# A change to a kernel

A Trainium2 kernel in raw Bass. Each change is traced through the code before it is run; then its result is given, and at the end why.

## The inputs

From the reference program:

~~~python
D_MODEL = 1024
BATCH = 1
SEQ = 512
DEPTH = 2
EPS = 1e-6
HEAD_DIM = 64
BRANCH_W = 512
N_BRANCH = 4
HG_HEADS = 8
HG_DK = 64
HG_DV = 64
HG_CHUNK = 64
MLA_HEADS = 8
MLA_Q_RANK = 256
MLA_KV_RANK = 128
MLA_NOPE = 64
MLA_ROPE = 32
MLA_V = 64
ROPE_BASE = 10000.0
MAX_POS_OFFSET = 4096
DIFF_HEADS = 4
DIFF_QK = 64
DIFF_V = 128
SWA_Q_HEADS = 8
SWA_KV_HEADS = 2
SWA_WINDOW = 128
Q_BLOCK = 128
N_EXPERTS = 16
N_GROUPS = 4
TOP_K = 2
D_FF_EXPERT = 256
IN_SPLITS = (
    HG_HEADS * HG_DK, HG_HEADS * HG_DK, HG_HEADS * HG_DV, HG_HEADS * HG_DV,
    MLA_Q_RANK, MLA_KV_RANK, MLA_ROPE,
    DIFF_HEADS * 2 * DIFF_QK, DIFF_HEADS * 2 * DIFF_QK, DIFF_HEADS * DIFF_V,
    SWA_Q_HEADS * HEAD_DIM, SWA_KV_HEADS * HEAD_DIM, SWA_KV_HEADS * HEAD_DIM,
    N_BRANCH * D_MODEL,
)
N_IN = sum(IN_SPLITS)
SPLIT_POINTS = tuple(sum(IN_SPLITS[:i + 1]) for i in range(len(IN_SPLITS) - 1))
kernel_name = 'hybrid_gated_hgrn2_mla_diff_swa_moe'
~~~

The reference program's inputs, by name, type and shape:

~~~text
x: float32 [1, 512, 1024]
c: float32 [1, 1024]
positions: int32 [1, 512]
ada_w: float32 [2, 1024, 6144]
ada_b: float32 [2, 6144]
norm_mix: float32 [2, 1024]
norm_ffn: float32 [2, 1024]
w_in: float32 [2, 1024, 8864]
hg_lb_logits: float32 [2, 512]
hg_onorm: float32 [2, 64]
mla_q_norm: float32 [2, 256]
mla_kv_norm: float32 [2, 128]
mla_w_uq: float32 [2, 256, 768]
mla_w_ukv: float32 [2, 128, 1024]
mla_qk_norm: float32 [2, 2, 96]
diff_qk_norm: float32 [2, 2, 64]
diff_lam: float32 [2, 4, 64]
diff_onorm: float32 [2, 128]
swa_qk_norm: float32 [2, 2, 64]
swa_sinks: float32 [2, 8]
w_branch: float32 [2, 4, 512, 1024]
w_out: float32 [2, 1024, 1024]
router_w: float32 [1024, 16]
router_bias: float32 [16]
moe_w_gate: float32 [2, 16, 1024, 256]
moe_w_up: float32 [2, 16, 1024, 256]
moe_w_down: float32 [2, 16, 256, 1024]
~~~

## The kernel

This version passes the check below. Parts that the changes do not touch are left out, as marked.

~~~python
import math
from contextlib import ExitStack, contextmanager
import numpy as np
import concourse.bass as bass
from concourse import mybir
from concourse.alu_op_type import AluOpType as ALU
F32, F32R, I32 = mybir.dt.float32, mybir.dt.float32r, mybir.dt.int32
ACT = mybir.ActivationFunctionType
AX = mybir.AxisListType.X
P = 128
D, S, DEPTH = 1024, 512, 2
NT, NC = S // P, D // P
# ... lines 13 to 22 left out
RING = 4
# ... lines 24 to 49 left out
NCOLP = 6 * NC + 2 * NC
PRIMED = "emptied handed slot_used sq_used qk_used attn_used tile_used added params_used qs_ready split_used x_ready".split()
class Program:
    def __init__(self, eng, name, rate):
        self.eng, self.name, self.rate = eng, name, rate
        self.count, self.frames = {}, []
    def value(self, kind, sem, less=0):
# ... lines 57 to 59 left out
        for loop, i, before in self.frames:
# ... lines 61 to 69 left out
    def mark(self, sem, n=1):
        key = "seen", sem.name
        self.count[key] = self.count.get(key, 0) + n
    def next(self, sem, n=1):
        self.mark(sem, n)
        return self.value("seen", sem)
    def so_far(self, sem):
        return self.value("seen", sem)
    def gives(self, sem, n=1):
        key = "sent", sem.name
        self.count[key] = self.count.get(key, 0) + n
        return n
    def given(self, sem, less=0):
        return self.value("sent", sem, less)
# ... lines 84 to 177 left out
def param_count(l):
    return 48 + 16 * len(ROWS) + (32 if l == 0 else 0)
# ... lines 180 to 183 left out
def build(nc, a, out, rate):
    with ExitStack() as ctx:
# ... lines 186 to 193 left out
        X = sb("X", NC, S)
        H = sb("H", NC, S)
        M16 = sb("M16", 4096)
        Y = sb("Y", NB, NT, S)
# ... lines 198 to 201 left out
        SQKV = sb("SQKV", NT, 768)
        SC = sb("SC", 6, S)
        ident = sb("ident", P)
        ones = sb("ones", P)
# ... lines 206 to 210 left out
        pcols = sb("pcols", P)
        colT = sb("colT", NCOLP)
        mod = sb("mod", 6 * NC)
# ... lines 214 to 251 left out
        weigh = sb("weigh", 2, NT)
# ... lines 253 to 260 left out
        ps = ctx.enter_context(nc.psum_tensor("ps", [P, 8, 512], F32))
        def signal(name):
            return ctx.enter_context(nc.semaphore(name))
        def signals(name, n=2):
            return [signal(f"{name}{i}") for i in range(n)]
        filled, emptied, handed = (signals(n, 8) for n in ("filled", "emptied", "handed"))
        slot_loaded, slot_used = (signals(n, RING) for n in ("slot_loaded", "slot_used"))
        (sq_ready, sq_used, d_ready, e_ready, qs_ready, ks_ready, qk_used, attn_used, tile_used,
         added, split_used, high_ready, split_ready) = (signals(n) for n in (
             "sq_ready", "sq_used", "d_ready", "e_ready", "qs_ready", "ks_ready", "qk_used",
             "attn_used", "tile_used", "added", "split_used", "high_ready", "split_ready"))
        place_loaded, over_loaded = signals("place_loaded", SLOTS), signals("over_loaded", AHEAD)
# ... lines 273 to 281 stand in the diff
        (inputs_loaded, seteven_loaded, params_loaded, out_stored) = (signal(n) for n in (
            "inputs_loaded", "seteven_loaded", "params_loaded", "out_stored"))
        gates_stored, gates_loaded = signals("gates_stored"), signals("gates_loaded")
        vector_step, scalar_step, pool_step = (
            signal(n) for n in ("vector_step", "scalar_step", "pool_step"))
        (constants_ready, setup_ready, tables_ready, gates_done, gates_copied, gates_ready,
         gates_used, stage_done, x_spilled, x_back, even_loaded, odd_loaded,
         params_used, lamsum_ready, lamexp_ready, h_ready, decay_step, log_ready,
# ... lines 290 to 296 stand in the diff
             "params_used", "lamsum_ready", "lamexp_ready", "h_ready",
             "decay_step", "log_ready", "k_ready",
# ... lines 299 to 305 stand in the diff
        x_dram = nc.dram_tensor("x_cols", (P, NC * S), F32).ap()
        y_dram = nc.dram_tensor("y_rows", (2 * S, D), F32).ap()
        block = ctx.enter_context(nc.Block())
# ... lines 309 to 311 left out
        def bank(b, n=512):
            return ps[:, b, 0:n]
        def bank3(b, k, n):
            return ps[:, b, 0:k * n].rearrange("p (k n) -> p k n", k=k)
        def tt(t):
            return slice(t * P, (t + 1) * P)
        def heads(ap, n):
            return ap.rearrange("p (h d) -> p h d", h=n)
        def flat(ap):
            return ap.rearrange("p a b -> p (a b)")
# ... lines 322 to 325 left out
        def half(ap, j, a):
# ... lines 327 to 341 left out
        sqkv = flat(SQKV[:, :, :])
# ... lines 343 to 348 left out
        sc = flat(SC[:, :, :])
# ... lines 350 to 390 left out
        where_both = sc[:, 2 * S:2 * S + 4 * NT * BLOCKS].rearrange("p (f n b) -> p f n b", f=2, b=BLOCKS)
        place_of, whole = heads(sc[:, 5 * S:5 * S + 2 * NT * NE], 2), heads(sc[:, 5 * S + 128:5 * S + 320], 3)
        over = sc[:, 5 * S + 320:5 * S + 320 + EXTRA * NE]
        iota_i = nc.alloc_sbuf_tensor_at("iota_i", [P, P], I32, offset=place["SC"])
        gated = [sc[:, i * S:i * S + FF] for i in range(2)]
        hidden = [sc[:, i * S + FF:(i + 1) * S] for i in range(2)]
        hidden_T = heads(sc[:, 4 * S:4 * S + FF], 2)
        y_rows = flat(CM[:, :, :])[:, 0:D], spare[:, 0:D]
        y_two = [heads(flat(Y[:, t]), 2) for t in range(NT)]
# ... lines 400 to 405 stand in the diff
            return SQKV[:, t, 0:512].rearrange("p (a g d) -> p g a d", a=4, g=2)[:, u]
        def norm_of(step, t):
            if step == "hg_norm":
                return hgO[:, t], SC[:, 0], HEADS, HD
            if step == "c_norm":
                w, at = ((QR, 0), (KVR, QR))[t]
                return CM[:, :, at:at + w], sc[:, 0:NT * w], NT, w
            if step == "up":
                return qk_tile[t % 2], sc[:, 0:1536], 2 * HEADS, QKD
# ... lines 415 to 420 left out
        def _(eng):
            p = Program(eng, "sp", rate)
            def alone():
                eng.sem_inc(waited, 1)
# ... lines 425 to 454 left out
            def rows_of_ada(l, section, i, to, sem):
                w = layer("ada_w", l).rearrange("(k p) n -> p k n", p=P)
                eng.dma_start(heads(to, 2), w[:, 2 * i:2 * i + 2, bass.ds(section * D, D)]).then_inc(sem, p.gives(sem, 16))
            def row_load(l, i):
                rows_of_ada(l, 1, i, late_ada[i], row_loaded[i])
            def params(l):
                eng.wait_ge(params_used, p.so_far(params_used))
# ... lines 462 to 482 left out
            for l in range(DEPTH):
# ... lines 484 to 493 left out
                def late(i):
                    for u in range(2):
                        w = layer("ada_w", l).rearrange("(k p) n -> p k n", p=P)
                        eng.dma_start(heads(late_ada[i % 2 * 2 + u], NC),
                                      w[:, :, bass.ds(4 * D + (2 * i + u) * 256, 256)]).then_inc(
                            (even_loaded, odd_loaded)[i % 2], p.gives((even_loaded, odd_loaded)[i % 2], 16))
                FIRST = dict(hf="hf", hq="hq", hi="hi", hg="hg", cq="cq", ckv="ckv", c="dq", d="sq", gate="gate")
                for key in RING_ORDER:
# ... lines 502 to 510 left out
                    if kind == "ada":
                        if i >= RING:
                            ada_load(l, key)
                    elif kind == "branch":
                        if i >= 4:
                            eng.wait_ge(gates_used, p.next(gates_used))
# ... lines 517 to 523 stand in the diff
                        if i == 3:
                            for n in range(2):
                                eng.wait_ge(gates_stored[n], p.given(gates_stored[n]))
                                alone()
# ... lines 528 to 567 left out
                for t in range(NT):
                    eng.wait_ge(h_copied, p.next(h_copied, 2))
                    alone()
                    eng.dma_start(hd[:, t], h_tok[t]).then_inc(h_stored, p.gives(h_stored, 16))
                for b, m in RELEASES:
                    p.mark(expert_used)
                    if b + AHEAD < BLOCKS and SEQ[b + AHEAD] < NE:
                        eng.wait_ge(expert_used, p.so_far(expert_used))
                        alone()
                        expert(b + AHEAD, m)
                if l + 1 < DEPTH:
                    done_at = p.so_far(expert_used) - len(RELEASES) + 1
                    for i in range(RING - 1):
                        eng.wait_ge(expert_used, done_at + last_use({j: at for at, j in slot_ring.items()}[
# ... lines 582 to 602 left out
        def _(eng):
# ... lines 604 to 606 left out
            def alone():
                eng.sem_inc(waited, 1)
            owed = []
            def later(sem):
                owed.append(sem)
            def free(b):
                eng.wait_ge(emptied[b], p.so_far(emptied[b]))
                eng.wait_ge(handed[b], p.so_far(handed[b]))
            def mm(o, lhsT, rhs, start=True, stop=True, last=False, transpose=False):
                if transpose:
                    ins = nc.tensor.transpose(o, lhsT, rhs)
                else:
                    ins = nc.tensor.matmul(o, lhsT, rhs, start=start, stop=stop)
                if owed and not last:
                    ins.then_inc(owed[0], p.gives(owed.pop(0)))
                return ins
            def turn(o, src, k=P, last=False):
                return mm(o, src, ident[0:k, 0:k], last=last, transpose=True)
# ... lines 625 to 627 left out
            def warm(n, b):
                free(b)
                for _ in range(n):
                    mm(bank(b, 2 * P), ident[:, :], flat(lmask[:, 0:2]))
# ... lines 632 to 645 left out
            def product(b, w, m, ready=None):
                for k in range(NC):
                    if ready is not None:
                        eng.wait_ge(act_ready, ready[k])
# ... lines 650 to 653 left out
            def tokens(key, n=256, banks=(0, 2, 1, 3), order=range(NT)):
# ... lines 655 to 662 left out
                for sem in used:
                    later(sem)
            def features(key, banks, ready=None):
# ... lines 666 to 677 left out
                for sem in used:
                    later(sem)
            def gates(kind, n, units):
# ... lines 681 to 686 left out
                for at in range(lo, hi):
# ... lines 688 to 695 left out
                    if k == NC - 1:
                        ins.then_inc(gates_done, p.gives(gates_done))
                        if c % 2:
                            for sem in used:
                                later(sem)
            eng.wait_ge(ident_ready, p.next(ident_ready))
            eng.wait_ge(inputs_loaded, p.next(inputs_loaded, 64))
            for c in range(NC):
                b = 2 + c % 2
                free(b)
                for t in range(NT):
                    last = t == NT - 1
                    ins = turn(ps[:, b, tt(t)], xin[:, t, tt(c)], last=last)
                    if last:
                        ins.then_inc(filled[b], p.gives(filled[b]))
# ... lines 711 to 716 stand in the diff
                eng.wait_ge(sq_ready[c % 2], p.next(sq_ready[c % 2]))
                ins = mm(bank(2), ones[:, :], SC[:, c % 2], c == 0, c == NC - 1, last=True)
                if c == NC - 1:
                    ins.then_inc(filled[2], p.gives(filled[2]))
                    p.mark(handed[2])
                    later(sq_used[c % 2])
                else:
                    ins.then_inc(sq_used[c % 2], p.gives(sq_used[c % 2]))
            def y_turn(src, br):
                for t in range(NT):
# ... lines 727 to 730 left out
                    else:
                        eng.wait_ge(emptied[t % 2], p.so_far(emptied[t % 2]))
# ... lines 733 to 893 left out
            def section(b, s=0):
                free(b)
                eng.wait_ge(summed, p.next(summed))
                for m in range(NC):
                    last = m == NC - 1
                    ins = mm(ps[:, b, m:m + 1], acc[s][:, tt(m)], ones[:, 0:1], last=last)
                    if last:
                        ins.then_inc(filled[b], p.gives(filled[b]))
                        p.mark(emptied[b])
            def mod_part(n, ks=range(2)):
                w = heads(late_ada[n], 2)
                if ks[0] == 0:
                    if n == 0:
                        free(7)
                        free(6)
                    eng.wait_ge(row_loaded[n], p.next(row_loaded[n], 16))
                for k in ks:
                    c = 2 * n + k
                    for half in range(2):
                        b, last = 7 - half, c == NC - 1
                        ins = mm(ps[0:1, b, :], cact[:, c:c + 1], w[:, k, half * 512:(half + 1) * 512], c == 0, last,
                                 last=last)
                        if last:
                            ins.then_inc(filled[b], p.gives(filled[b]))
                            p.mark(emptied[b])
            def row_section(b):
                free(b)
                for half in range(2):
                    eng.wait_ge(emptied[7 - half], p.so_far(emptied[7 - half]))
                    for m in range(4 * half, 4 * half + 4):
                        last = m == NC - 1
                        ins = mm(ps[:, b, m:m + 1], mod_row[:, tt(m)], ones[0:1, 0:1], last=last)
                        if last:
                            ins.then_inc(filled[b], p.gives(filled[b]))
                            p.mark(emptied[b])
            def do(step, i):
# ... lines 930 to 961 left out
                elif step == "swa_turn":
                    eng.wait_ge(gained, p.next(gained, 4))
                    for t in range(NT):
# ... lines 965 to 972 left out
                        turn(ps[:, 3, 0:P], SQKV[:, t, 512:640], last=True).then_inc(
# ... lines 974 to 986 left out
            mod_part(0)
            mod_part(1)
            free(2)
            eng.wait_ge(summed, p.next(summed))
            for t in range(NT):
                ins = mm(ps[:, 2, tt(t)], ones[:, :], diag[:, tt(t)], last=t == NT - 1)
            ins.then_inc(filled[2], p.gives(filled[2]))
            p.mark(handed[2])
# ... lines 995 to 1012 stand in the diff
                    features(("hf", u), (0, 1), ready if u == 0 else None)
                for u in range(2):
                    features(("hq", u), ((2, 3), (6, 7))[u])
# ... lines 1016 to 1021 left out
                warm(6, 5)
# ... lines 1023 to 1034 left out
                for b in (2, 3):
                    eng.wait_ge(emptied[b], p.so_far(emptied[b]))
# ... lines 1037 to 1053 left out
                for u in range(4):
# ... lines 1055 to 1062 left out
                    for sem in used:
                        later(sem)
# ... lines 1065 to 1129 left out
                def gate_up(j):
                    i = j % 2
                    eng.wait_ge(act_ready, p.next(act_ready, 6))
                    if j >= 2:
                        eng.wait_ge(hidden_ready[i], p.so_far(hidden_ready[i]))
# ... lines 1135 to 1143 left out
                def hidden_turn(j):
                    i = j % 2
                    eng.wait_ge(hidden_ready[i], p.so_far(hidden_ready[i]))
                    if j:
                        eng.wait_ge(hidden_copied, p.so_far(hidden_copied))
                    for k in range(2):
                        ins = turn(ps[:, 3, tt(k)], hidden[i][:, k::2], last=k == 1)
                    ins.then_inc(hidden_turned, p.gives(hidden_turned))
                    p.mark(hidden_copied)
                def down(j):
                    s = (3 * j + 2) % SLOTS
                    w = heads(experts[s], 2)
                    eng.wait_ge(hidden_copied, p.so_far(hidden_copied))
                    if SEQ[j] < NE:
                        eng.wait_ge(place_loaded[s], p.next(place_loaded[s], 16))
                    for f in range(2):
                        if j:
                            eng.wait_ge(y_ready[f], p.so_far(y_ready[f]))
# ... lines 1162 to 1164 left out
                        ins.then_inc(down_done[f], p.gives(down_done[f]))
# ... lines 1166 to 1174 left out
                    if j:
                        down(j - 1)
                    if j < BLOCKS:
                        hidden_turn(j)
# ... lines 1179 to 1205 stand in the diff
            for t in range(NT):
                for f in range(2):
                    free(f)
                    for k in range(4):
                        last = k == 3
                        ins = turn(ps[:, f, tt(k)], X[:, 4 * f + k, tt(t)], last=last)
# ... lines 1212 to 1215 left out
        def _(eng):
            p = Program(eng, "act", rate)
            def split_high(key, parts=None):
                j, n = ring_place(l, key)
                i, m = split_place(l, key)
                size, at = split_size(key), 0
                if parts is None or parts == 0:
                    eng.wait_ge(slot_loaded[j], 64 * (n + 1))
                    eng.wait_ge(split_used[i], m + 1)
                if parts is not None:
                    size, at = SLOT // 4, SLOT // 4 * parts
                act(high[i][:, at:at + size], ring[:, j, at:at + size], ACT.Copy).then_inc(
                    high_ready[i], p.gives(high_ready[i], 4 if parts is None else 1))
            def acts_high(src, dst, after=None):
                for x, y in zip(src, dst):
                    if after is not None:
                        eng.wait_ge(after, p.next(after))
                    act(y, x, ACT.Copy).then_inc(act_high, p.gives(act_high))
# ... lines 1234 to 1247 left out
            for c in range(NC):
                b = 2 + c % 2
                eng.wait_ge(filled[b], p.next(filled[b]))
                act(X[:, c], bank(b), ACT.Copy).then_inc(emptied[b], p.gives(emptied[b]))
# ... lines 1252 to 1255 left out
            for t in range(NT):
                act(flat(H[:, 2 * t:2 * t + 2]), xin[:, t], ACT.Square, accum_out=ssq[:, t:t + 1]).then_inc(
                    squares_ready, p.gives(squares_ready))
            eng.wait_ge(setup_ready, p.next(setup_ready))
            act(lbw[:, 1], lbw[:, 1], ACT.Exp, scale=-1.0).then_inc(scalar_step, p.gives(scalar_step))
# ... lines 1261 to 1272 left out
            def feature_norm(ready=False):
                for c in range(NC):
                    i = c % 2
                    if ready:
                        if c == 2:
                            split_high(("out", 3))
                        eng.wait_ge(handed[i], p.next(handed[i]))
                    eng.wait_ge(sq_used[i], p.so_far(sq_used[i]))
                    p.mark(sq_used[i])
                    act(SC[:, i], X[:, c], ACT.Square).then_inc(sq_ready[i], p.gives(sq_ready[i]))
                mean_root()
            def mean_root():
                eng.wait_ge(filled[2], p.next(filled[2]))
                act(SC[:, 2], bank(2), ACT.Ln, scale=1.0 / D, bias=consts[:, 0:1]).then_inc(
                    scalar_step, p.gives(scalar_step))
                eng.wait_ge(scalar_step, p.given(scalar_step))
                act(SC[:, 2], SC[:, 2], ACT.Exp, scale=-0.5).then_inc(handed[2], p.gives(handed[2]))
# ... lines 1290 to 1348 left out
            def do(step_, i):
# ... lines 1350 to 1362 left out
                elif step_ == "c_turn":
                    for t in range(NT):
                        b = 2 + t % 2
                        eng.wait_ge(filled[b], p.next(filled[b]))
                        act(cT[:, 0:3, tt(t)], bank3(b, 3, P), ACT.Copy).then_inc(
                            emptied[b], p.gives(emptied[b]))
                elif step_ == "up":
                    qk = heads(qk_tile[i % 2], 2 * HEADS)
                    eng.wait_ge(tile_used[i % 2], p.so_far(tile_used[i % 2]))
                    p.mark(tile_used[i % 2])
                    for f in range(2):
                        eng.wait_ge(filled[6 + f], p.next(filled[6 + f]))
                        kv = bank3(6 + f, 4, P)
                        act(qk[:, HEADS + 4 * f:HEADS + 4 * f + 4, 0:NOPE], kv[:, :, 0:NOPE], ACT.Copy).then_inc(
                            scalar_step, p.gives(scalar_step))
                        eng.wait_ge(scalar_step, p.given(scalar_step))
                        act(heads(mlaV[:, i, f * 256:(f + 1) * 256], 4), kv[:, :, NOPE:], ACT.Copy).then_inc(
# ... lines 1380 to 1382 left out
                elif step_ == "turn":
                    for f in range(4):
# ... lines 1385 to 1389 left out
                        act(dst, bank3(b, 4, P)[0:QKD], ACT.Copy).then_inc(sem, p.gives(sem))
                elif step_ == "dif_turn":
                    for t in range(NT):
                        for f in range(2):
                            eng.wait_ge(filled[2 + f], p.next(filled[2 + f]))
                            act((difQ, difK)[f][:, :, tt(t)], bank3(2 + f, 4, P), ACT.Copy).then_inc(
                                emptied[2 + f], p.gives(emptied[2 + f]))
                elif step_ == "swa_turn":
                    for t in range(NT):
                        eng.wait_ge(filled[2], p.next(filled[2]))
                        act(swaQ[:, :, tt(t)], bank3(2, 4, P), ACT.Copy).then_inc(
                            emptied[2], p.gives(emptied[2]))
                        eng.wait_ge(filled[3], p.next(filled[3]))
                        act(swaK[:, tt(t)], bank(3, P), ACT.Copy).then_inc(emptied[3], p.gives(emptied[3]))
                elif step_ == "sweep":
                    sweep(i)
                if (step_, i) in AFTER:
                    split_high(AFTER[step_, i])
            for l in range(DEPTH):
                if l == 0:
                    mean_root()
                    eng.dma_start(x_dram, flat(X[:, :, :])).then_inc(x_spilled, p.gives(x_spilled, 16))
                    eng.wait_ge(setup_ready, p.next(setup_ready))
                    act(sinT[:, :, :], angk[:, 0], ACT.Sin).then_inc(tables_ready, p.gives(tables_ready))
                    act(cosT[:, :, :], angk[:, 1], ACT.Sin).then_inc(tables_ready, p.gives(tables_ready))
# ... lines 1415 to 1425 stand in the diff
                eng.wait_ge(x_spilled, p.given(x_spilled))
                shift(0, H_hi, act_high)
                for u in range(2):
                    split_high(("hq", u))
                L, fb, kf = flat(hgO), flat(hgB), flat(hgK)
# ... lines 1431 to 1433 left out
                act(L, L, ACT.Exp, scale=-1.0).then_inc(scalar_step, p.gives(scalar_step))
# ... lines 1435 to 1442 left out
                act(L, L, ACT.Exp, scale=-1.0).then_inc(scalar_step, p.gives(scalar_step))
# ... lines 1444 to 1446 left out
                for c in range(4):
                    b = (2, 3, 6, 7)[c]
                    eng.wait_ge(filled[b], p.next(filled[b]))
                    act(hgQ[:, c], bank(b), ACT.Silu).then_inc(emptied[b], p.gives(emptied[b]))
# ... lines 1451 to 1453 left out
                for u in range(2):
                    for t in range(NT):
                        b = 2 + t % 2
                        eng.wait_ge(filled[b], p.next(filled[b]))
                        act(TM[:, t, 512 + u * 256:512 + (u + 1) * 256], bank(b, 256), ACT.Silu).then_inc(
# ... lines 1459 to 1469 left out
                for pr in range(4):
                    for j in range(9):
# ... lines 1472 to 1478 left out
                        else:
                            eng.wait_ge(ks_ready[i], p.so_far(ks_ready[i]))
                            eng.wait_ge(qs_ready[i], p.so_far(qs_ready[i]))
                            act(hgE[i], hgB[:, pr], ACT.Exp).then_inc(e_ready[i], p.gives(e_ready[i]))
                        if j == 3:
# ... lines 1484 to 1486 left out
                            act(KdT[pr % 2], bank3(2, 4, P), ACT.Copy).then_inc(emptied[2], p.gives(emptied[2]))
# ... lines 1488 to 1531 left out
                def token_rows(t):
                    for f in range(2):
                        eng.wait_ge(filled[2 + f], p.next(filled[2 + f]))
                        act(h_tok[t][:, f * 512:(f + 1) * 512], bank(2 + f), ACT.Copy).then_inc(
# ... lines 1536 to 1538 left out
                act(rt[:, 0], bank(7, NT * NE), ACT.Copy).then_inc(handed[7], p.gives(handed[7]))
                for t in range(1, NT):
                    token_rows(t)
                def turn_copy(j):
                    for f in range(2):
                        eng.wait_ge(turned[f], p.next(turned[f]))
                        act(rows_hi[j % 2][:, 4 * f:4 * f + 4], bank3((2, 0)[f], 4, P), ACT.Copy).then_inc(
                            act_high, p.gives(act_high))
                def pair_high(j):
# ... lines 1548 to 1553 left out
                    for q in range(4):
                        act(piece(pair_hi[j % 2], q), piece(pair_w[j % AHEAD], q), ACT.Copy).then_inc(
# ... lines 1556 to 1562 left out
                for j in range(BLOCKS + 1):
# ... lines 1564 to 1566 left out
                    if j < BLOCKS:
                        eng.wait_ge(gate_up_done[i], p.next(gate_up_done[i]))
                        act(gated[i], ps[:, 4 + i, 0:FF], ACT.Silu).then_inc(silu_ready, p.gives(silu_ready))
                    if j + 1 < BLOCKS:
                        turn_copy(j + 1)
                    if j:
                        k = (j - 1) % 2
                        eng.wait_ge(down_done[0], p.next(down_done[0]))
                        if j >= 3:
                            eng.wait_ge(y_stored[k], p.next(y_stored[k], 16))
                        act(y_rows[k][:, 0:512], bank(6), ACT.Copy).then_inc(y_ready[0], p.gives(y_ready[0]))
                    if j < BLOCKS:
                        eng.wait_ge(hidden_turned, p.next(hidden_turned))
# ... lines 1580 to 1592 stand in the diff
                    out_stored, p.gives(out_stored, 16))
            eng.wait_ge(out_stored, p.given(out_stored))
        @block.vector
        def _(eng):
            p = Program(eng, "dve", rate)
            def acts_low(src, dst, hi):
                for x, y, h in zip(src, dst, hi):
                    eng.wait_ge(act_high, p.next(act_high))
                    v.tensor_tensor(y, x, h.bitcast(F32), ALU.subtract).then_inc(act_ready, p.gives(act_ready))
            def ada(section, u, s=0, ks=range(NC), l=None):
# ... lines 1603 to 1608 left out
                if u == 2 and ks[-1] == NC - 1:
                    for j, n in places:
                        eng.wait_ge(slot_used[j], n + 2)
                    v.tensor_copy(done[:, s:s + 1], acc[s][:, 0:1]).then_inc(summed, p.gives(summed))
            def ada_late(i, ks):
# ... lines 1614 to 1618 left out
                if ks[-1] == NC - 1 and i % 2:
                        eng.wait_ge(vector_step, p.given(vector_step))
                        v.tensor_copy(done[:, 0:1], acc[0][:, 0:1]).then_inc(summed, p.gives(summed))
# ... lines 1622 to 1636 left out
            def split_low(key, parts=None):
                j = ring_place(l, key)[0]
                i, m = split_place(l, key)
                size, at = split_size(key), 0
                if parts is not None:
                    size, at = SLOT // 4, SLOT // 4 * parts
                eng.wait_ge(high_ready[i], 4 * m + (4 if parts is None else parts + 1))
                ins = v.tensor_tensor(low[j][:, at:at + size], ring[:, j, at:at + size],
                                      high[i][:, at:at + size].bitcast(F32), ALU.subtract)
                if parts is None or parts == 3:
                    ins.then_inc(split_ready[i], p.gives(split_ready[i]))
            def section(b, s):
                eng.wait_ge(filled[b], p.next(filled[b]))
                v.tensor_tensor(mod[:, bass.ds(s, NC)], bank(b, NC), colT[:, bass.ds(s, NC)], ALU.add).then_inc(
                    emptied[b], p.gives(emptied[b]))
# ... lines 1652 to 1656 left out
            def alone():
                eng.sem_inc(waited, 1)
# ... lines 1659 to 1738 left out
            def feature_norm(scale_at, norm_at, low=False):
                v.scalar_tensor_tensor(out=gain[:, :], in0=mod[:, scale_at:scale_at + NC], scalar=1.0,
                                            in1=colT[:, norm_at:norm_at + NC], op0=ALU.add, op1=ALU.mult).then_inc(
                    vector_step, p.gives(vector_step))
                eng.wait_ge(vector_step, p.given(vector_step))
                for c in range(NC):
                    v.scalar_tensor_tensor(out=H[:, c], in0=X[:, c], scalar=gain[:, c:c + 1], in1=SC[:, 2],
                                           op0=ALU.mult, op1=ALU.mult).then_inc(scaled, p.gives(scaled))
                    if low and c:
                        h_low(c - 1)
                if low:
                    h_low(NC - 1)
# ... lines 1751 to 1869 left out
            def do(step_, i):
# ... lines 1871 to 1887 left out
                elif step_ == "up":
                    qk = heads(qk_tile[i % 2], 2 * HEADS)
                    eng.wait_ge(tile_used[i % 2], p.so_far(tile_used[i % 2]))
# ... lines 1891 to 1895 left out
                    for f in range(2):
                        eng.wait_ge(filled[f], p.next(filled[f]))
                        v.tensor_copy(qk_tile[i % 2][:, f * 384:(f + 1) * 384], bank(f, 384)).then_inc(
# ... lines 1899 to 1904 left out
                elif step_ == "section":
                    section(4, i * NC)
                elif step_ == "sweep":
                    sweep(i)
                if (step_, i) in AFTER:
# ... lines 1910 to 1918 stand in the diff
                v.tensor_copy(lbc[:, :], pick(lbt[:, :, :], l)).then_inc(vector_step, p.gives(vector_step))
# ... lines 1920 to 1930 stand in the diff
                fb = hgB
                for c in range(4):
                    eng.wait_ge(filled[c % 2], p.next(filled[c % 2]))
                    v.tensor_copy(fb[:, c], bank(c % 2)).then_inc(emptied[c % 2], p.gives(emptied[c % 2]))
                    if c == 1:
                        split_low(("hq", 0))
                eng.wait_ge(emptied[0], p.given(emptied[0]))
                eng.wait_ge(emptied[1], p.given(emptied[1]))
                v.tensor_scalar(flat(hgK), flat(fb), -1.0, 0.0, ALU.mult, ALU.min).then_inc(
# ... lines 1940 to 1950 left out
                v.tensor_tensor(flat(fb), flat(fb), flat(hgO), ALU.subtract).then_inc(
# ... lines 1952 to 1957 left out
                v.memset(flat(DQK[:, 0:2]), 0.0).then_inc(vector_step, p.gives(vector_step))
                v.memset(DQK[:, 3], 0.0).then_inc(vector_step, p.gives(vector_step))
                v.memset(flat(Y[:, 0, 2:4]), 0.0).then_inc(vector_step, p.gives(vector_step))
# ... lines 1961 to 2189 left out
                def add_mixed(t):
                    eng.wait_ge(mixed_turned[t % 2], p.next(mixed_turned[t % 2]))
                    for c in range(NC):
                        ins = v.scalar_tensor_tensor(out=X[:, c, tt(t)], in0=ps[:, 4 * (t % 2) + c // 4, tt(c % 4)],
                                                     scalar=mod[:, 5 * NC + c:5 * NC + c + 1], in1=X[:, c, tt(t)],
                                                     op0=ALU.mult, op1=ALU.add)
                    sem = x_ready if t == NT - 1 else mixed_used
                    ins.then_inc(sem, p.gives(sem))
# ... lines 2198 to 2277 left out
                v.tensor_copy(over_i[:, :], over_e[:, 0]).then_inc(routed, p.gives(routed))
# ... lines 2279 to 2283 left out
                v.tensor_copy(find_i[:, :], find[:, 1]).then_inc(routed, p.gives(routed))
                def turn_low(j):
                    for f in range(2):
                        at = slice(4 * f, 4 * f + 4)
                        eng.wait_ge(act_high, p.next(act_high))
# ... lines 2289 to 2291 left out
                def pair_low(j):
                    for q in range(4):
                        eng.wait_ge(act_high, p.next(act_high))
# ... lines 2295 to 2299 left out
                for j in range(BLOCKS + 1):
# ... lines 2301 to 2303 left out
                    if j < BLOCKS:
                        eng.wait_ge(silu_ready, p.next(silu_ready))
# ... lines 2306 to 2309 left out
                    if j:
                        k = (j - 1) % 2
                        eng.wait_ge(down_done[1], p.next(down_done[1]))
# ... lines 2313 to 2331 stand in the diff
                    eng.wait_ge(filled[f], p.next(filled[f]))
                    v.tensor_copy(xin[:, t, f * 512:(f + 1) * 512], bank(f)).then_inc(
                        (emptied, handed)[f][f], p.gives((emptied, handed)[f][f]))
        @block.gpsimd
        def _(eng):
# ... lines 2337 to 2339 left out
            def alone():
                eng.sem_inc(waited, 1)
# ... lines 2342 to 2345 left out
            eng.memset(ident[:, :], 0.0).then_inc(pool_step, p.gives(pool_step))
# ... lines 2347 to 2349 left out
            eng.memset(ones[:, :], 1.0).then_inc(pool_step, p.gives(pool_step))
# ... lines 2351 to 2377 left out
            eng.iota(wrow_i[:, :], pattern=[[NE * P, DEPTH]], base=0, channel_multiplier=1).then_inc(
# ... lines 2379 to 2500 left out
~~~

## The check

Each version is built for the chip and then run in the instruction-level simulator with its race detector on. The run must end, and the outputs must be finite and agree with the reference within bounds. A version can fail by a data race, a semaphore race, a deadlock, NaN or inf, wrong values, a read of memory that it has not written, or a refusal by the build. The simulator fills memory that was never written with NaN and refuses most reads of bytes that still belong to an earlier tile.

## Change 1, to the kernel above

~~~diff
--- before.py
+++ after.py
@@ -273,9 +273,9 @@
         row_loaded = [place_loaded[s] for s in ROW_PLACES]
         early_loaded = [place_loaded[s] for s in EARLY_PLACES]
         (rows_gathered, rows_used, turned, gate_up_done, hidden_ready, down_done,
-         y_ready, y_stored, mixed, mixed_turned) = (signals(n) for n in (
+         y_ready, y_stored, mixed_turned) = (signals(n) for n in (
              "rows_gathered", "rows_used", "turned", "gate_up_done", "hidden_ready",
-             "down_done", "y_ready", "y_stored", "mixed", "mixed_turned"))
+             "down_done", "y_ready", "y_stored", "mixed_turned"))
         y_loaded, lifted = signals("y_loaded", NT), signals("lifted")
         c_loaded = signal("c_loaded")
         ident_ready = signal("ident_ready")
@@ -290,7 +290,7 @@
          k_ready, b_ready, qin_ready, edec_ready, squares_ready,
          sums_ready, rms_ready, gained, rowmax_ready, probs_ready, x_ready,
          h_copied, h_stored,
-         routed, expert_used, silu_ready, hidden_turned, hidden_copied, first_scaled, mixed_used,
+         routed, expert_used, silu_ready, hidden_turned, hidden_copied, diag_ready, mods_filled, mixed_used,
          scaled, summed, act_high, act_ready) = (signal(n) for n in (
              "constants_ready", "setup_ready", "tables_ready", "gates_done", "gates_copied",
              "gates_ready", "gates_used", "stage_done", "x_spilled", "x_back", "even_loaded", "odd_loaded",
@@ -299,7 +299,7 @@
              "b_ready", "qin_ready", "edec_ready", "squares_ready", "sums_ready", "rms_ready",
              "gained", "rowmax_ready", "probs_ready", "x_ready",
              "h_copied", "h_stored", "routed", "expert_used", "silu_ready", "hidden_turned",
-             "hidden_copied", "first_scaled", "mixed_used", "scaled", "summed", "act_high", "act_ready"))
+             "hidden_copied", "diag_ready", "mods_filled", "mixed_used", "scaled", "summed", "act_high", "act_ready"))
         waited = signal("waited")
         h_dram = nc.dram_tensor("h_rows", (S, D), F32).ap()
         gate_dram = nc.dram_tensor("gate_logits", (GATES // 4, P, 4, S), F32).ap()
@@ -400,6 +400,9 @@
         acc = spare[:, 0:D], sc[:, 4 * S:]
         mod_row = spare[0:1, 0:D]
         diag = sc[:, 2 * S:3 * S]
+        weigh_diag = sqkv[:, D:2 * D].rearrange("p (r t s) -> p r t s", r=2, t=NT)
+        x_tile = [heads(sc[:, i * D:(i + 1) * D], NC) for i in range(2)]
+        x_spill = x_dram.rearrange("p (c s) -> p c s", c=NC)
         def swa_cols(t, u):
             if u == 2:
                 return SQKV[:, t, 512:768]
@@ -517,7 +520,7 @@
                             alone()
                             gate_load(i - 2)
                         if i == 4:
-                            eng.wait_ge(x_spilled, p.next(x_spilled, 16))
+                            eng.wait_ge(x_spilled, p.next(x_spilled, 64 if l else 16))
                             alone()
                             eng.dma_start(flat(X[:, :, :]), x_dram).then_inc(x_back, p.gives(x_back, 16))
                         load(key, branch(i), l)
@@ -711,6 +714,27 @@
                         p.mark(emptied[b])
             eng.wait_ge(constants_ready, p.next(constants_ready))
             eng.wait_ge(tables_ready, p.next(tables_ready))
+            def tile_square_sum(t):
+                if t == 0:
+                    free(2)
+                eng.wait_ge(sq_ready[t % 2], p.next(sq_ready[t % 2]))
+                for c in range(NC):
+                    ins = mm(ps[:, 2, tt(t)], ones[:, :], x_tile[t % 2][:, c], c == 0, c == NC - 1, last=c == NC - 1)
+                if t == NT - 1:
+                    ins.then_inc(filled[2], p.gives(filled[2]))
+                    p.mark(handed[2])
+                    later(sq_used[t % 2])
+                else:
+                    ins.then_inc(sq_used[t % 2], p.gives(sq_used[t % 2]))
+            def next_mods():
+                eng.wait_ge(summed, p.next(summed))
+                for m in range(NC):
+                    mm(ps[:, 3, NCOLP + m:NCOLP + m + 1], acc[1][:, tt(m)], ones[:, 0:1])
+                for half in range(2):
+                    eng.wait_ge(emptied[7 - half], p.so_far(emptied[7 - half]))
+                for m in range(NC):
+                    ins = mm(ps[:, 3, NCOLP + NC + m:NCOLP + NC + m + 1], mod_row[:, tt(m)], ones[0:1, 0:1], last=m == NC - 1)
+                ins.then_inc(mods_filled, p.gives(mods_filled))
             def square_sum(c):
                 if c == 0:
                     free(2)
@@ -995,18 +1019,15 @@
             mod_part(2)
             mod_part(3)
             for l in range(DEPTH):
-                free(0)
-                eng.wait_ge(params_loaded, p.next(params_loaded, param_count(l)))
-                alone()
-                turn(ps[:, 0, 0:NCOLP], pcols[0:NCOLP, :], k=NCOLP, last=True).then_inc(
-                    filled[0], p.gives(filled[0]))
-                p.mark(emptied[0])
-                if l:
-                    for c in range(NC):
-                        square_sum(c)
-                    warm(3, 5)
-                row_section(0)
-                section(1, 1)
+                if l == 0:
+                    free(0)
+                    eng.wait_ge(params_loaded, p.next(params_loaded, param_count(l)))
+                    alone()
+                    turn(ps[:, 0, 0:NCOLP], pcols[0:NCOLP, :], k=NCOLP, last=True).then_inc(
+                        filled[0], p.gives(filled[0]))
+                    p.mark(emptied[0])
+                    row_section(0)
+                    section(1, 1)
                 warm(5, 5)
                 ready = [p.next(h_ready) for _ in range(NC)]
                 for u in range(2):
@@ -1179,27 +1200,38 @@
                 for f in range(2):
                     eng.wait_ge(y_ready[f], p.so_far(y_ready[f]))
                     alone()
+                eng.wait_ge(diag_ready, p.next(diag_ready))
                 if l + 1 < DEPTH:
                     for i in ROW_PLACES:
                         p.mark(place_loaded[i], loads(i))
-                    mod_part(0)
-                    mod_part(1)
+                    for n in range(RING):
+                        mod_part(n)
+                    eng.wait_ge(params_loaded, p.next(params_loaded, param_count(l + 1)))
+                    alone()
+                    turn(ps[:, 3, 0:NCOLP], pcols[0:NCOLP, :], k=NCOLP)
+                else:
+                    warm(20, 2)
                 for t in range(NT):
-                    warm(((20, 2, 2, 2), (6, 0, 0, 0))[l + 1 < DEPTH][t], 2)
-                    if l + 1 < DEPTH and t:
-                        mod_part(*((2, (0, 1)), (3, (0,)), (3, (1,)))[t - 1])
-                    eng.wait_ge(mixed[t % 2], p.next(mixed[t % 2]))
+                    if l + 1 == DEPTH and t:
+                        warm(2, 2)
+                    eng.wait_ge(y_loaded[t], p.next(y_loaded[t], 16))
                     if t >= 2:
                         eng.wait_ge(mixed_used, p.next(mixed_used))
-                    for f in range(2):
-                        b = 4 * (t % 2) + f
-                        for k in range(4):
-                            c = 4 * f + k
-                            ins = turn(ps[:, b, tt(k)], y_two[t][:, 1, tt(c)], last=f == 1 and k == 3)
+                    for c in range(NC):
+                        for r in range(2):
+                            ins = mm(ps[:, 4 * (t % 2) + c // 4, tt(c % 4)], y_two[t][:, r, tt(c)], weigh_diag[:, r, t],
+                                     r == 0, r == 1, last=(c, r) == (NC - 1, 1))
                     ins.then_inc(mixed_turned[t % 2], p.gives(mixed_turned[t % 2]))
+                    if l + 1 < DEPTH and t == 2:
+                        tile_square_sum(0)
                 p.mark(mixed_used)
                 p.mark(x_ready)
-                warm(4, 2)
+                if l + 1 < DEPTH:
+                    next_mods()
+                    for t in range(1, NT):
+                        tile_square_sum(t)
+                else:
+                    warm(4, 2)
                 eng.wait_ge(x_ready, p.so_far(x_ready))
                 alone()
                 settle()
@@ -1415,11 +1447,18 @@
                     row_copy()
                 else:
                     exp_and_ln()
-                    eng.wait_ge(x_ready, p.so_far(x_ready))
-                    eng.dma_start(x_dram, flat(X[:, :, :])).then_inc(x_spilled, p.gives(x_spilled, 16))
                     row_copy()
-                    feature_norm()
-                for u in range(2):
+                    for t in range(NT):
+                        sem, i = x_ready if t == NT - 1 else mixed_used, t % 2
+                        eng.wait_ge(sem, p.next(sem))
+                        eng.wait_ge(sq_used[i], p.so_far(sq_used[i]))
+                        p.mark(sq_used[i])
+                        act(x_tile[i], X[:, :, tt(t)], ACT.Square).then_inc(sq_ready[i], p.gives(sq_ready[i]))
+                        eng.dma_start(x_spill[:, :, tt(t)], X[:, :, tt(t)]).then_inc(x_spilled, p.gives(x_spilled, 16))
+                        if t == NT - 2:
+                            split_high(("hf", 0))
+                    mean_root()
+                for u in range(1 if l else 0, 2):
                     split_high(("hf", u))
                 if l == 0:
                     exp_and_ln()
@@ -1580,13 +1619,9 @@
                         act(hidden_T, bank3(3, 2, P), ACT.Copy).then_inc(hidden_copied, p.gives(hidden_copied))
                 for k in range(2):
                     p.mark(y_stored[k], 16)
-                eng.wait_ge(routed, p.next(routed, 2))
-                p.mark(routed, 3)
-                for t in range(NT):
-                    eng.wait_ge(y_loaded[t], p.next(y_loaded[t], 16))
-                    act(y_two[t][:, 0], y_two[t][:, 0], ACT.Copy, scale=weigh[:, 0, t:t + 1]).then_inc(
-                        first_scaled, p.gives(first_scaled))
-                p.mark(x_ready)
+                if l + 1 < DEPTH:
+                    eng.wait_ge(y_stored[1], p.so_far(y_stored[1]))
+                p.mark(routed, 5)
             for t in range(NT):
                 eng.wait_ge(handed[1], p.next(handed[1]))
                 eng.dma_start(out.rearrange("b (t p) d -> p (b t) d", p=P)[:, t], xin[:, t]).then_inc(
@@ -1910,9 +1945,17 @@
                     split_low(AFTER[step_, i])
             for l in range(DEPTH):
                 at_layer = l
-                eng.wait_ge(filled[0], p.next(filled[0]))
-                v.tensor_copy(colT[:, :], bank(0, NCOLP)).then_inc(emptied[0], p.gives(emptied[0]))
-                eng.wait_ge(emptied[0], p.given(emptied[0]))
+                if l == 0:
+                    eng.wait_ge(filled[0], p.next(filled[0]))
+                    v.tensor_copy(colT[:, :], bank(0, NCOLP)).then_inc(emptied[0], p.gives(emptied[0]))
+                    eng.wait_ge(emptied[0], p.given(emptied[0]))
+                else:
+                    split_low(("hf", 0))
+                    eng.wait_ge(mods_filled, p.next(mods_filled))
+                    v.tensor_copy(colT[:, :], bank(3, NCOLP)).then_inc(vector_step, p.gives(vector_step))
+                    eng.wait_ge(vector_step, p.given(vector_step))
+                    v.tensor_tensor(mod[:, 0:2 * NC], ps[:, 3, NCOLP:NCOLP + 2 * NC], colT[:, 0:2 * NC], ALU.add).then_inc(
+                        vector_step, p.gives(vector_step))
                 eng.wait_ge(params_loaded, p.next(params_loaded, param_count(l)))
                 v.tensor_copy(lic[:, :], pick(litab[:, :, :], l)).then_inc(vector_step, p.gives(vector_step))
                 eng.wait_ge(vector_step, p.given(vector_step))
@@ -1920,11 +1963,12 @@
                 eng.wait_ge(vector_step, p.given(vector_step))
                 p.mark(filled[6])
                 p.mark(filled[7])
-                split_low(("hf", 0))
-                for s in (1, 0):
-                    section(1 - s, s * NC)
-                for b in range(2):
-                    eng.wait_ge(emptied[b], p.given(emptied[b]))
+                if l == 0:
+                    split_low(("hf", 0))
+                    for s in (1, 0):
+                        section(1 - s, s * NC)
+                    for b in range(2):
+                        eng.wait_ge(emptied[b], p.given(emptied[b]))
                 eng.wait_ge(handed[2], p.next(handed[2]))
                 feature_norm(NC, 48, low=True)
                 split_low(("hf", 1))
@@ -2313,19 +2357,20 @@
                         if j >= 3:
                             eng.wait_ge(y_stored[k], p.next(y_stored[k], 16))
                         v.tensor_copy(y_rows[k][:, 512:1024], bank(1)).then_inc(y_ready[1], p.gives(y_ready[1]))
+                    if j == 1:
+                        eng.wait_ge(h_stored, p.next(h_stored, 16 * NT))
+                        eng.wait_ge(routed, p.given(routed))
+                        for t in range(NT):
+                            for r in range(2):
+                                ins = v.tensor_scalar(weigh_diag[:, r, t], ident[:, :], weigh[:, r, t:t + 1], None, ALU.mult)
+                        ins.then_inc(diag_ready, p.gives(diag_ready))
                 for k in range(2):
                     p.mark(y_stored[k], 16)
                 if l + 1 < DEPTH:
                     for u in (0, 2):
                         ada(0, u, 1, l=l + 1)
                 for t in range(NT):
-                    eng.wait_ge(first_scaled, p.next(first_scaled))
-                    v.scalar_tensor_tensor(out=y_two[t][:, 1], in0=y_two[t][:, 1], scalar=weigh[:, 1, t:t + 1],
-                                           in1=y_two[t][:, 0], op0=ALU.mult, op1=ALU.add).then_inc(
-                        mixed[t % 2], p.gives(mixed[t % 2]))
-                    if t:
-                        add_mixed(t - 1)
-                add_mixed(NT - 1)
+                    add_mixed(t)
                 eng.wait_ge(x_ready, p.given(x_ready))
             for t in range(NT):
                 for f in range(2):
~~~

### Trace

1. Hunks in order.
- Semaphores: `mixed` and `first_scaled` go; `diag_ready` and `mods_filled` come.
- New views: `weigh_diag` (SQKV columns 1024 to 2047), `x_tile` (SC columns 0 to 2047), `x_spill`.
- SP: the `x_spilled` wait adds 64 for `l` = 1.
- PE: `tile_square_sum` (bank 2, `sq_ready`, `sq_used`) and `next_mods` (bank 3, `summed`, `mods_filled`).
- PE layer head: transpose, `row_section` and `section` for layer 0 only.
- PE layer tail: four `mod_part` on banks 6 and 7, `colT` transpose into bank 3, mixing by matmul into banks 0, 1, 4, 5.
- ACT head: per-tile squares and spills; `split_high(("hf", 0))` moves.
- ACT tail: scaling of `y_two` goes; a `y_stored[1]` wait comes.
- DVE head: reads `colT` and `mod` from bank 3; `split_low(("hf", 0))` moves.
- DVE tail: writes `weigh_diag` at `j == 1`; `add_mixed` alone.

2. `x_spilled`. ACT gives 16 in layer 0 and 4 × 16 in layer 1, total 80. SP waits 16, then 80, and ACT's `p.given(x_spilled)` is 80. Both are full counts, so every spill has landed.

3. `weigh_diag`. 2 × 4 × 128 = 1024 columns, inside the 3072 of SQKV. DVE writes all eight blocks after `h_stored` reaches 64 (layer 1: 128), the full count of SP's four stores. `eng.wait_ge(routed, p.given(routed))` covers `weigh` if DVE writes it before its last `routed` increment; those lines are left out. PE reads after `diag_ready`, one give and one wait per layer. Most of the other tenants of these SQKV columns are left out.

4. Mixing matmuls. `lhsT` is `y_two[t][:, r, tt(c)]`, tokens by features; `rhs` is the diagonal; the output is features by tokens, the layout `add_mixed` reads. `r == 0` starts and `r == 1` adds, then the next `c` starts. The Trainium skill, PSUM — Partial Sum Buffer, says a start clears the bank's written-bits and keeps the data; each group is closed by then. Banks 0/1 and 4/5 are reused at t = 2, 3 behind `mixed_used` 1 and 2. `y_loaded[t]` moves from ACT to PE with the same 16.

5. `mixed_used` and `x_ready` on ACT. DVE gives `mixed_used` three times and `x_ready` once per layer. ACT at `l` = 1 waits `mixed_used` 1, 2, 3. The old pair, `p.mark(x_ready)` then `so_far`, and the new `p.next(x_ready)` give the same value. PE's t = 2 waits `mixed_used` 1, which of the mixing loop's signals needs only `mixed_turned[0]`: no cycle.

6. `sq_used` and `sq_ready`. Both are balanced at entry, `sq_used` with its primed 1. ACT t = 0, 1 pass at once. PE's `tile_square_sum(0)` gives `sq_used[0]`, releasing ACT t = 2; tile 1 releases ACT t = 3; tile 3 gives `filled[2]` and owes `sq_used[1]`, paid by `settle()` or the next matmul. ACT marks two of each and PE gives two of each. Tile 1 comes after `next_mods`, which needs `summed` (DVE's `ada`, before `add_mixed`) and `emptied[7]`, `emptied[6]` from `row_copy`, which precedes ACT's tile loop. Nothing there waits on tile 1.

7. Does `x_tile` land on live SC bytes? `x_tile[0]` is columns 0 to 1023, the old `gated` and `hidden`, finished before `y_ready`. `x_tile[1]` is 1024 to 2047 and includes `SC[:, 2]`. `mean_root` writes `SC[:, 2]` after `filled[2]`, which rides on the last matmul reading `x_tile[1]`; matmuls complete in program order. `acc[1]` starts at 2048 and is disjoint. `where_both` also starts at 1024; its readers are left out.

8. Bank 2. `free(2)` precedes tile 0. `turn_copy` reads bank 2 before ACT's last `y_rows` copy, whose `y_ready[0]` PE waits on. Each tile's group of eight closes before the next start, and no other write enters bank 2 at `l` = 0, since `warm(20, 2)` belongs to the last layer.

9. Bank 3. `NCOLP` = 64, so the transpose fills columns 0 to 63 and `next_mods` 64 to 79. The last reader, ACT's `hidden_T` copy, is covered by `down`'s `hidden_copied` wait. `acc[1]` goes to `mod[:, 0:8]` and `mod_row` to `mod[:, 8:16]`, as `section(1, 0)` and `section(0, NC)` had it. DVE reads after `mods_filled`; its add reads one PSUM input, which is legal. `feature_norm` then reads `mod[:, 8:16]` with no wait of its own in front, but `eng.wait_ge(vector_step, p.given(vector_step))` after the `lic` copy covers the add. The overwrite of `mod[:, 0:16]` and `colT` follows DVE's `x_ready` self-wait. PE's next write to bank 3, `features(("hq", 0), (2, 3))`, follows `h_ready`, which follows both reads. The `filled[0]`, `filled[1]` and `emptied` steps vanish on both engines alike.

10. Bank 6 and 7 under the earlier `mod_part`. `mod_part(0)` follows the `y_ready` waits as before. `filled[7]`, `filled[6]` now fire before the mixing loop; before, they fired at t = 3, ahead of that step's wait for `mixed[1]`.

11. Does the earlier `row_copy` overwrite `y_rows[1]` during its store? `mod_row = spare[0:1, 0:D]` and `y_rows[1] = spare[:, 0:D]` share bytes. Before, ACT's `y_loaded` and `x_ready` waits ordered this; both go. The new line `eng.wait_ge(y_stored[1], p.so_far(y_stored[1]))` stands in. With blocks 0 to B−1 and k = (j−1) % 2, stores on slot k number its blocks; ACT waits once per block from block 2 on and marks 16 more, so `so_far` equals the full count of slot 1's stores. Closed by that wait.

12. The removed ACT block also held `eng.wait_ge(routed, p.next(routed, 2))`, now a mark of 5, the same total; `weigh` is no longer read there. The removed DVE `first_scaled` waits carried `y_loaded` to DVE; `add_mixed` inherits it through `mixed_turned`. In the last layer `xin` writes follow `filled[f]`, after PE's `x_ready` wait, hence after all reads of `y_two`.

13. `params_loaded` and `split_high(("hf", 0))`. PE's counts add in the same order, but the wait moves ahead of the mixing loop. SP's `params(l + 1)` must not depend on `x_ready`; the SP lines and the giver of `params_used` are left out. ACT's split at t = 2 waits `slot_loaded` and `split_used`; the printed SP tail gates ring loads on `expert_used` only. DVE's `split_low` follows its `x_ready` self-wait and precedes the `mods_filled` wait; `mods_filled` needs nothing later from DVE. Each of `("hf", 0)` and `("hf", 1)` is split once per layer on both engines.

14. Precision. The weighting now happens in an fp32 matmul, one non-zero term per product, as the kernel's other plain fp32 matmuls with `ones`; values match the old scale-and-add up to rounding.

15. Weighing. No printed line shows a fault: counts balance, banks are guarded, groups close before the next start. The riskiest new access is `row_copy` writing `mod_row` over `y_rows[1]`, closed by the `y_stored[1]` wait. Left open by omitted lines are the earlier `params_loaded` wait, `where_both` under `x_tile[1]` and the tenants under `weigh_diag`. The forecast is a pass.

Verdict before the run: it passes the check (chance of passing: 66 in 100).

### Result

The version passed the check. It also gave the right result on a Trainium2 chip.

## Why change 1 passed

A near version failed with a data race:

~~~text
PsumBankConflict: PSUM bank conflict (core 0): DVE READ(ps) and the earlier PE WRITE(ps) both use PSUM bank 3, partitions 0-31, and nothing orders them: the earlier instruction is PE instruction #4931 and engine DVE is only synchronized with PE instructions through #4923.
Prior Instruction I-7981 :  PE Matmult out=[dt.float32@ps_set+1607:[[4096, 128], [1, 1]]] in=[dt.float32@ones_set:[[128, 128], [1, 1]], dt.float32@SC_set+2944:[[3072, 128], [1, 128]]] start_tensor_calc=True stop_tensor_calc=True tile_size=(128, 128) tile_position=(0, 0) 
[cut]
~~~

From that version to this one:

~~~diff
--- before.py
+++ after.py
@@ -1209,6 +1209,5 @@
                     eng.wait_ge(params_loaded, p.next(params_loaded, param_count(l + 1)))
                     alone()
-                    turn(ps[:, 3, 0:NCOLP], pcols[0:NCOLP, :], k=NCOLP, last=True).then_inc(
-                        mods_filled, p.gives(mods_filled))
+                    turn(ps[:, 3, 0:NCOLP], pcols[0:NCOLP, :], k=NCOLP)
                 else:
                     warm(20, 2)
@@ -1952,6 +1951,10 @@
                     eng.wait_ge(emptied[0], p.given(emptied[0]))
                 else:
+                    split_low(("hf", 0))
                     eng.wait_ge(mods_filled, p.next(mods_filled))
                     v.tensor_copy(colT[:, :], bank(3, NCOLP)).then_inc(vector_step, p.gives(vector_step))
+                    eng.wait_ge(vector_step, p.given(vector_step))
+                    v.tensor_tensor(mod[:, 0:2 * NC], ps[:, 3, NCOLP:NCOLP + 2 * NC], colT[:, 0:2 * NC], ALU.add).then_inc(
+                        vector_step, p.gives(vector_step))
                 eng.wait_ge(params_loaded, p.next(params_loaded, param_count(l)))
                 v.tensor_copy(lic[:, :], pick(litab[:, :, :], l)).then_inc(vector_step, p.gives(vector_step))
@@ -1961,15 +1964,10 @@
                 p.mark(filled[6])
                 p.mark(filled[7])
-                split_low(("hf", 0))
                 if l == 0:
+                    split_low(("hf", 0))
                     for s in (1, 0):
                         section(1 - s, s * NC)
                     for b in range(2):
                         eng.wait_ge(emptied[b], p.given(emptied[b]))
-                else:
-                    eng.wait_ge(mods_filled, p.next(mods_filled))
-                    v.tensor_tensor(mod[:, 0:2 * NC], ps[:, 3, NCOLP:NCOLP + 2 * NC], colT[:, 0:2 * NC], ALU.add).then_inc(
-                        vector_step, p.gives(vector_step))
-                    eng.wait_ge(vector_step, p.given(vector_step))
                 eng.wait_ge(handed[2], p.next(handed[2]))
                 feature_norm(NC, 48, low=True)
~~~

The change most easily breaks at PSUM bank 3, which now holds the `colT` transpose (columns 0 to 63) and the `next_mods` results (64 to 79). In the near version the transpose carried its own `mods_filled` increment, so DVE's `v.tensor_copy(colT[:, :], bank(3, NCOLP))` had its wait met before `next_mods`, and nothing ordered it against those writes.

The message fits. I-7981 multiplies `ones` with `SC_set+2944` (2048 + 7 × 128, block m = 7 of `acc[1]`) into `ps_set+1607` (3 × 512 + 71, column `NCOLP` + 7). The DVE read is not printed, but the code fixes it: `add_mixed` reads banks 0, 1, 4 and 5, and the add into `mod` stood behind the second `mods_filled` wait, which leaves the `colT` copy. DVE was synchronized only through #4923, and the write is #4931.

The columns differ, yet they conflict. The Trainium skill, PSUM — Partial Sum Buffer, states that a PE write and a DVE read in one bank and quadrant collide even on disjoint columns, with an error status and wrong data. The near version on a chip: not run.

In this version the transpose no longer increments `mods_filled`. Its only increment is `ins.then_inc(mods_filled, p.gives(mods_filled))` on the last matmul of `next_mods`, and both DVE reads stand behind `eng.wait_ge(mods_filled, p.next(mods_filled))`. The same page says matmuls complete in program order, so that increment covers the transpose and all 16 matmuls.

The trace in hindsight. Step 9 decided it: "DVE reads after `mods_filled`", with columns 0 to 63 and 64 to 79 correct. It did not name the hazard of disjoint columns in one bank, and step 15 ranked `row_copy` riskier than bank 3.



Steps 3, 7, 10, 11 and 13 rested on left-out lines (`weigh`'s writer, `where_both`'s readers, `row_copy`, the `y_stored` stores, `params`), as did step 9's order of bank 3's next write after `h_ready`. The run settles step 15's doubts: no deadlock from the earlier `params_loaded` wait, and no race reported under `x_tile[1]` or `weigh_diag`.

To carry over. To carry over, when several PE results are packed into different columns of one PSUM bank, check that the first DVE or ACT read of that bank is ordered against every PE write to the same bank and quadrant, for instance by a releasing semaphore that rides on the last of these writes or on a later matmul, or by PE waiting for the read before its next write there, since ordering is needed per bank and quadrant, not per column.
